# A change to a kernel

A Trainium2 kernel in raw Bass. Each change is traced through the code before it is run; then its result is given, and at the end why.

## The inputs

From the reference program:

~~~python
D_MODEL = 1024
BATCH = 1
SEQ = 512
DEPTH = 2
CHUNK = 64
Q_BLOCK = 128
N_BUCKETS = 32
MAX_DISTANCE = 128
EPS = 1e-6
A_HEADS = D_MODEL // 256
A_QK_DIM = 64
A_V_DIM = 2 * A_QK_DIM
A_WIDTH = A_HEADS * A_V_DIM
CONV_CH = D_MODEL // 2
CONV_WIDTH = 31
EVEN_IN = 3 * A_WIDTH + 2 * CONV_CH
GLA_HEADS = 4
GLA_KEY = D_MODEL // 2
GLA_VAL = D_MODEL
GLA_DK = GLA_KEY // GLA_HEADS
GLA_DV = GLA_VAL // GLA_HEADS
GATE_RANK = 16
GATE_TAU = 16.0
ODD_IN = 2 * GLA_KEY + 2 * GLA_VAL + GATE_RANK
PEER_HEADS = 8
N_KEYS = 128
N_EXPERTS = N_KEYS * N_KEYS
PEER_TOPK = 16
PEER_KEY_DIM = 256
PEER_HALF = PEER_KEY_DIM // 2
TOKEN_BLOCK = 128
kernel_name = "hybrid_diffattn_conformer_gla_peer"
_drawn_inputs = setup_inputs
def setup_inputs(seed: int = 0) -> dict:
    key = jax.random.key(seed)
    ks = iter(jax.random.split(key, 32))
    f32 = jnp.float32
    n_even = (DEPTH + 1) // 2
    n_odd = DEPTH // 2
    def nrm(shape, scale):
        return jax.random.normal(next(ks), shape, f32) * scale
    def gain(shape):
        return 1.0 + nrm(shape, 0.02)
    return {
        "x": nrm((BATCH, SEQ, D_MODEL), 1.0),
        "rel_bias": nrm((N_BUCKETS, A_HEADS), 0.1),
        "ln_mix": gain((DEPTH, D_MODEL)),
        "ln_ffn": gain((DEPTH, D_MODEL)),
        "even_w_in": nrm((n_even, D_MODEL, EVEN_IN), D_MODEL ** -0.5),
        "lam_q1": nrm((n_even, A_QK_DIM), 0.1),
        "lam_k1": nrm((n_even, A_QK_DIM), 0.1),
        "lam_q2": nrm((n_even, A_QK_DIM), 0.1),
        "lam_k2": nrm((n_even, A_QK_DIM), 0.1),
        "subln_g": gain((n_even, A_V_DIM)),
        "conv_w": nrm((n_even, CONV_WIDTH, CONV_CH), CONV_WIDTH ** -0.5),
        "conv_b": nrm((n_even, CONV_CH), 0.02),
        "conv_ln_g": gain((n_even, CONV_CH)),
        "conv_ln_b": nrm((n_even, CONV_CH), 0.02),
        "even_w_out": nrm((n_even, A_WIDTH + CONV_CH, D_MODEL), (A_WIDTH + CONV_CH) ** -0.5),
        "odd_w_in": nrm((n_odd, D_MODEL, ODD_IN), D_MODEL ** -0.5),
        "w_gate2": nrm((n_odd, GATE_RANK, GLA_KEY), GATE_RANK ** -0.5),
        "b_gate2": nrm((n_odd, GLA_KEY), 0.1),
        "gla_norm_g": gain((n_odd, GLA_DV)),
        "odd_w_out": nrm((n_odd, GLA_VAL, D_MODEL), GLA_VAL ** -0.5),
        "peer_w_query": nrm((DEPTH, D_MODEL, PEER_HEADS * PEER_KEY_DIM), D_MODEL ** -0.5),
        "peer_sub_keys": nrm((DEPTH, PEER_HEADS, 2, N_KEYS, PEER_HALF), PEER_HALF ** -0.5),
        "peer_u": nrm((DEPTH, N_EXPERTS, D_MODEL), D_MODEL ** -0.5),
        "peer_v": nrm((DEPTH, N_EXPERTS, D_MODEL), 0.25),
        "ln_final": gain((D_MODEL,)),
    }
def setup_inputs(seed=0):
    import zlib
    import numpy as np
    out = dict(_drawn_inputs(seed))
    spreads = {}
    factors = {'lam_q1': 63.302,
     'conv_ln_g': 2.825,
     'conv_ln_b': 3.035,
     'gla_norm_g': 14.551,
     'ln_final': 8.117,
     'ln_ffn': 3.034,
     'subln_g': 2.951}
    for name, (base, spread) in spreads.items():
        noise = np.random.default_rng([zlib.crc32(name.encode()), seed]).standard_normal(out[name].shape)
        drawn = base * np.exp(spread * noise) if base else spread * noise
        out[name] = __import__('jax').numpy.asarray(drawn.astype(out[name].dtype))
    for name, factor in factors.items():
        out[name] = (out[name] * factor).astype(out[name].dtype)
    return out
~~~

## The kernel

This version passes the check below. Parts that the changes do not touch are left out, as marked.

~~~python
import math
from contextlib import ExitStack
import numpy as np
import concourse.bass as bass
from concourse import mybir
F32 = mybir.dt.float32
BF16 = mybir.dt.bfloat16
U32 = mybir.dt.uint32
ALU = mybir.AluOpType
ACT = mybir.ActivationFunctionType
AX = mybir.AxisListType.X
P = 128
D = 1024
T = 512
KD = D // P
TT = T // P
EPS = 1e-6
HEADS = 4
DV = 128
QK = 64
CT = 4
TAPS = 31
LAM_INIT = 0.8 - 0.6 * math.exp(0.0)
NEG = -1e30
CHUNK = 64
# ... lines 26 to 32 stand in the diff
REL = 640
TPG = 4
NG = NK // TPG
# ... lines 36 to 38 left out
GT = 1
TD = T - GT * P
DT = TT - GT
# ... lines 42 to 50 left out
C_GAIN = 0
# ... lines 52 to 54 left out
C_LNG = C_CONVB + CT
C_LNB = C_LNG + CT
C_GLAG = C_LNB + CT
C_LAM = C_GLAG + 2
NCOL = C_LAM + 4
K_ID = 0
# ... lines 61 to 65 left out
A_RAW = 0
# ... lines 67 to 75 left out
def build(nc, x_d, cols_d, const_d, hot_d, relb_d, wmix_d, wz_d, wg2_d, wq_d, u_d, ur0_d, ur1_d, v0_d, v1_d,
# ... lines 77 to 82 left out
    with ExitStack() as ctx:
# ... lines 84 to 88 left out
        xnT = sb("xnT", [P, KD, T])
        xnh = sb("xnh", [P, KD, TD], BF16)
        xnl = sb("xnl", [P, KD, TD], BF16)
        cols = sb("cols", [P, NCOL])
        const = sb("const", [P, NCONST])
        iota_2 = sb("iota_2", [P, P, 2], BF16)
        zeros = sb("zeros", [P, T], BF16)
        epsc = sb("epsc", [P, 1])
# ... lines 97 to 101 left out
        std = sb("std", [P, TT])
        rstd = sb("rstd", [P, TT])
# ... lines 104 to 111 left out
        hss = sb("hss", [P, 16])
        hstd = sb("hstd", [P, 16])
        hrstd = sb("hrstd", [P, 16])
        dcy = sb("dcy", [P, HEADS, NCH])
        arena = sb("arena", [P, ARENA])
        ps = ctx.enter_context(nc.psum_tensor("ps", [P, 8, 512], F32))
# ... lines 118 to 129 left out
        ident = const[:, K_ID:K_ID + P]
# ... lines 131 to 134 left out
        wblk = [view(A_RAW + 4096 * s, KD, 512) for s in range(2)]
# ... lines 136 to 162 left out
        g_qT = view(8192, HEADS, T)
        g_k = view(10240, TT, 512)
        g_v = view(12288, TT, D)
        g_g = view(16384, TT, D)
        g_nla = view(20480, TT, 512)
        g_dec = view(22528, TT, 512)
        g_st = view(24576, NCH, HEADS, DVG)
        g_rl = view(24576, TT, 512)
        g_ab = view(26624, TT, 512)
        g_oT = view(32768, KD, T)
        g_z = view(36864, T)
        g_w2 = view(37376, T)
# ... lines 175 to 211 left out
        f_g = view(0, D)
        f_y = view(4096, TT, D)
        consts_in = sem("consts_in")
        x_in = [sem(f"x_in{tt}") for tt in range(TT)]
        lnf_in = sem("lnf_in")
        wg2_in = sem("wg2_in")
# ... lines 218 to 221 left out
        w_in = [sem(f"w_in{s}") for s in range(2)]
# ... lines 223 to 225 left out
        pool_prep = sem("pool_prep")
        norm_std = sem("norm_std")
        xs_ready = sem("xs_ready")
        xt_done = sem("xt_done")
        xt_low = sem("xt_low")
        xt_high = sem("xt_high")
        xn_split = sem("xn_split")
        p_done = sem("p_done")
        p_free = sem("p_free")
        o_done = sem("o_done")
        o_free = sem("o_free")
        tr_done = sem("tr_done")
        tr_free = sem("tr_free")
# ... lines 239 to 258 left out
        hstd_ready = sem("hstd_ready")
        heads_ready = sem("heads_ready")
        lg_abs = sem("lg_abs")
        nla_ready = sem("nla_ready")
        kdec_ready = sem("kdec_ready")
        kv_done = sem("kv_done")
        st_ready = sem("st_ready")
# ... lines 266 to 300 left out
        out_done = sem("out_done")
        block = ctx.enter_context(nc.Block())
        NB0, NB1 = 7, 9
# ... lines 304 to 316 stand in the diff
                sp.dma_start(x[:, tt], x_d[tt * P:(tt + 1) * P]).then_inc(x_in[tt], 16)
            x_load(0)
            sp.dma_start(const[:], const_d).then_inc(consts_in, 16)
            sp.dma_start(cols[:], cols_d).then_inc(consts_in, 16)
# ... lines 321 to 323 left out
            x_load(2)
            x_load(3)
            def block_load(b):
# ... lines 327 to 333 stand in the diff
            def peer_loads(L):
                T0, G0 = STREAM * L, 2 * NG * L
                def head_load(h):
                    sp.wait_ge(s_done, h + (PH * L + 1))
                    sp.dma_start(qk_w, wq_d[L, h]).then_inc(wq_in, 16)
                if L == 0:
                    sp.wait_ge(p_done, U0)
                else:
                    sp.wait_ge(kdec_ready, TT)
# ... lines 343 to 348 left out
                def stream_load(src, g, s):
                    sp.wait_ge(hi_ready, T0 + TPG * (g - 1))
                    sp.wait_ge(lo_ready, T0 + TPG * (g - 1))
                    sp.dma_start(rawf[s], src).then_inc(raw_in[s], 16)
# ... lines 353 to 381 left out
            skewed = bass.AP(skew_d.tensor, P - 1, [[REL - 1, P], [P * REL, HEADS], [1, T]])
# ... lines 383 to 386 left out
            sp.wait_ge(hi_ready, STREAM)
            sp.wait_ge(lo_ready, STREAM)
            block_load(NB0)
# ... lines 390 to 396 stand in the diff
            sp.wait_ge(hi_ready, 2 * STREAM)
            sp.wait_ge(lo_ready, 2 * STREAM)
            sp.dma_start(f_g, lnf_d).then_inc(lnf_in, 16)
            for tt in range(TT):
                sp.wait_ge(xs_ready, 4 * TT + tt + 1)
                sp.dma_start(out_d[tt * P:(tt + 1) * P], f_y[:, tt]).then_inc(y_out, 16)
            sp.wait_ge(y_out, 16 * TT)
        @block.gpsimd
        def _(pool):
            pool.memset(m_up[:, :, 0:TAPS - 1], 0.0).then_inc(pool_prep, 1)
# ... lines 407 to 412 left out
                at = bass.IndirectOffsetOnAxis(ap=eidx[:, g % P:g % P + 1], axis=0)
                pool.indirect_dma_start(ring[n % NBUF], None, ur_d[L] if g < P else vr_d[L], at).then_inc(gat_in[n % NBUF], 16)
            for g in range(2 * P):
# ... lines 416 to 422 stand in the diff
        def _(act):
            act.sem_inc(g_read, 2)
# ... lines 425 to 431 left out
            def norm_tile(k, tt):
                if k == 0:
                    act.wait_ge(x_in[tt], 16)
                else:
                    act.wait_ge(x_new, TT * (k - 1) + tt + 1)
                act.activation((m_xs if k == 0 else xs)[:, tt], x[:, tt], ACT.Square, accum_out=ss[:, tt:tt + 1])
                act.drain()
                act.activation(std[:, tt:tt + 1], ss[:, tt:tt + 1], ACT.Sqrt, bias=epsc[:], scale=1.0 / D).then_inc(norm_std, 1)
            def norm_low(k, tt):
                act.wait_ge(xt_done, 2 * (TT * k + tt) + 1)
                for kd in range(KD // 2):
                    last = act.activation(xnT[:, kd, tt * P:(tt + 1) * P], ps[:, turn_bank(k, tt), kd * P:(kd + 1) * P], ACT.Copy,
                                          scale=cols[:, C_GAIN + KD * k + kd:C_GAIN + KD * k + kd + 1])
                last.then_inc(xt_low, 1)
# ... lines 446 to 451 left out
            unit = [0]
            def unit_out(dst, func=ACT.Copy, scale=1.0, rows=P):
                j = unit[0]
                unit[0] += 1
                act.wait_ge(p_done, j + 1)
                act.activation(dst, ps[0:rows, j % 2], func, scale=scale).then_inc(p_free, 1)
            def mixer0():
# ... lines 459 to 476 left out
                def exps(u):
                    act.wait_ge(nm_ready, u + 1)
                    n = P * (u // HEADS + 1)
                    for s in range(2):
                        act.activation(m_e[u % 3][:, s, 0:n], m_e[u % 3][:, s, 0:n], ACT.Exp, scale=-1.0,
                                       bias=nmax[:, u, s:s + 1], accum_out=esum[:, u, s:s + 1]).then_inc(e_ready, 1)
                def evac(u):
# ... lines 484 to 487 left out
                    act.activation(m_pT[:, u % 2, 0:n], ps[:, 6, 0:n], ACT.Copy).then_inc(pt_out, 1)
# ... lines 489 to 494 left out
                def heads_root(at):
                    act.drain()
                    act.activation(hstd[:, at], hss[:, at], ACT.Sqrt, bias=epsc[:], scale=1.0 / DV).then_inc(hstd_ready, 1)
                exps(0)
                for u in range(16):
# ... lines 500 to 504 left out
                    if u == 3:
                        j = unit[0]
                        unit[0] += 1
                        act.wait_ge(p_done, j + 1)
                        act.activation(m_std, ps[:, j % 2], ACT.Sqrt, bias=epsc[:], scale=1.0 / (CT * P)).then_inc(cstd_ready, 1)
                        act.drain().then_inc(p_free, 1)
                    if u == 4:
                        unit_out(m_v[:, 1])
                    if u == 6:
                        for ct in range(CT):
                            act.wait_ge(cn_ready, ct + 1)
                            act.activation(m_cat[:, CT + ct], m_y[:, ct], ACT.Silu, bias=cols[:, C_LNB + ct:C_LNB + ct + 1],
                                           scale=cols[:, C_LNG + ct:C_LNG + ct + 1]).then_inc(conv_out, 1)
# ... lines 518 to 530 left out
                heads_root(slice(12, 16))
                for tt in range(TT):
                    act.wait_ge(tr_done, tt + 1)
                    act.activation(m_cat[:, 0:HEADS, tt * P:(tt + 1) * P], ps[:, 2 + tt].rearrange("p (h t) -> p h t", h=HEADS),
# ... lines 535 to 541 stand in the diff
                    act.wait_ge(p_done, j + 1)
                    act.activation(g_rl[:, tt], ps[:, j % 2], ACT.Relu, scale=-1.0)
                    act.activation(g_ab[:, tt], ps[:, j % 2], ACT.Abs).then_inc(p_free, 1)
                act.drain()
# ... lines 546 to 552 stand in the diff
                j = unit[0]
                unit[0] += 1
                act.wait_ge(p_done, j + 1)
                act.activation(dcy[:].rearrange("p h c -> p (h c)"), ps[:, j % 2, 0:HEADS * NCH], ACT.Exp,
                               scale=-1.0 / TAU).then_inc(p_free, 1)
                for tt in range(TT):
                    unit_out(g_k[:, tt])
# ... lines 560 to 575 stand in the diff
                if first is not None:
                    act.wait_ge(raw_in[s // TPG], first)
                act.wait_ge(tile_used, n + 1)
                act.activation(hi[:, s], raw[s // TPG][:, s % TPG], ACT.Copy).then_inc(hi_ready, 1)
            def peer(L):
# ... lines 581 to 604 left out
                def queries_out(h):
                    act.wait_ge(q_done, h + (PH * L + 1))
                    act.activation(qT.rearrange("p a b -> p (a b)"), ps[:, 2:4].rearrange("p a b -> p (a b)"),
                                   ACT.Copy).then_inc(q_out, 1)
                def scores_out(h):
                    act.wait_ge(s_done, h + (PH * L + 2))
                    act.wait_ge(topk_done, h + (PH * L + 1))
                    act.activation(sc.rearrange("p a s n -> p (a s n)"), ps[:, 4:6].rearrange("p a b -> p (a b)"),
                                   ACT.Copy).then_inc(s_out, 1)
                def gates_out(b):
# ... lines 615 to 618 left out
                    act.activation(gst[c % 2].rearrange("p g (q t) -> p (g q) t", q=TPG)[:, :, (b % 4) * BT:(b % 4 + 1) * BT],
                                   ps[:, at:at + 2].rearrange("p a (t n) -> p n (a t)", t=4),
                                   ACT.Copy).then_inc(g_read, 1)
# ... lines 622 to 664 left out
        def _(dve):
# ... lines 666 to 675 left out
            def norm_tile(k, tt):
                dve.wait_ge(norm_std, TT * k + tt + 1)
                dve.reciprocal(rstd[:, tt:tt + 1], std[:, tt:tt + 1])
                dve.drain()
                dve.tensor_scalar((m_xs if k == 0 else xs)[:, tt], x[:, tt], rstd[:, tt:tt + 1], None, ALU.mult).then_inc(xs_ready, 1)
            def norm_high(k, tt):
                dve.wait_ge(xt_done, 2 * (TT * k + tt) + 2)
                for kd in range(KD // 2, KD):
                    at = (kd - KD // 2) * P
                    last = dve.tensor_scalar(xnT[:, kd, tt * P:(tt + 1) * P], ps[:, turn_bank(k, tt) + 1, at:at + P],
                                             cols[:, C_GAIN + KD * k + kd:C_GAIN + KD * k + kd + 1], None, ALU.mult)
                last.then_inc(xt_high, 1)
            def norm_split(k, tt):
                norm_high(k, tt)
                if tt >= GT:
                    dve.wait_ge(xt_low, TT * k + tt + 1)
                    src, at = xnT[:, :, tt * P:(tt + 1) * P], slice((tt - GT) * P, (tt - GT + 1) * P)
# ... lines 693 to 697 left out
            def project_out(m):
                for tt in range(TT):
                    for dh in range(2):
                        j = outs[0]
                        outs[0] += 1
                        dve.wait_ge(o_done, j + 1)
                        xp = x[:, tt, dh * 512:(dh + 1) * 512]
                        dve.tensor_tensor(xp, xp, ps[:, j % 2], ALU.add).then_inc(o_free, 1)
                        if tt and dh == 0:
                            norm_split(2 * m + 1, tt - 1)
                    dve.drain().then_inc(x_new, 1)
                    norm_tile(2 * m + 1, tt)
            def mixer0():
# ... lines 711 to 755 left out
                def combine(u):
# ... lines 757 to 763 left out
                    dve.scalar_tensor_tensor(e1, e2, ratio[:, u:u + 1], e1, ALU.mult, ALU.add).then_inc(p_ready, 1)
                def values_out(u):
                    dve.wait_ge(ao_done, u + 1)
                    dve.tensor_scalar(m_ao[:, u // HEADS, (u % HEADS) * DV:(u % HEADS + 1) * DV], ps[:, 7, 0:DV],
                                      einv[:, u, 0:1], None, ALU.mult).then_inc(ao_out, 1)
                def scale_heads(tt):
                    for h in range(HEADS):
                        u = HEADS * tt + h
                        a = m_ao[:, tt, h * DV:(h + 1) * DV]
                        dve.tensor_scalar(a, a, hrstd[:, u:u + 1], None, ALU.mult).then_inc(heads_ready, 1)
                logits(0)
                logits(1)
                for u in range(16):
                    combine(u)
                    if u == 0:
                        dve.wait_ge(st_done, 1)
                        for ct in range(CT):
                            dve.scalar_tensor_tensor(m_y[:, ct], ps[:, 7], -1.0 / (CT * P), m_y[:, ct],
                                                     ALU.mult, ALU.add).then_inc(yc_ready, 1)
# ... lines 783 to 792 left out
                    if u == 5:
                        for ct in range(CT):
                            dve.tensor_tensor(m_y[:, ct], m_y[:, ct], m_rs, ALU.mult).then_inc(cn_ready, 1)
                values_out(14)
                dve.wait_ge(hstd_ready, 1)
# ... lines 798 to 801 left out
                scale_heads(1)
                scale_heads(2)
                dve.wait_ge(hstd_ready, 2)
                dve.reciprocal(hrstd[:, 12:16], hstd[:, 12:16])
                dve.drain()
                scale_heads(3)
                project_out(0)
            def mixer1():
                dve.wait_ge(lg_abs, 1)
                dve.tensor_tensor(g_nla, g_rl, g_ab, ALU.add).then_inc(nla_ready, 1)
# ... lines 812 to 846 stand in the diff
            def split_lo(n, s, first):
                if first is not None:
                    dve.wait_ge(raw_in[s // TPG], first)
                dve.wait_ge(hi_ready, n + 1)
                dve.tensor_tensor(lo[:, s], raw[s // TPG][:, s % TPG], hi[:, s], ALU.subtract).then_inc(lo_ready, 1)
            def peer(L):
# ... lines 853 to 877 left out
                def sums(count):
                    for _ in range(count):
                        if taken[0] < 2 * P:
                            row, g = taken_in()
                            dve.scalar_tensor_tensor(x[:, 0], row, cf[:, g:g + 1], x[:, 0], ALU.mult, ALU.add).then_inc(gat_free, 1)
# ... lines 883 to 988 left out
                def hots(b):
# ... lines 990 to 996 left out
                    dve.tensor_tensor(hot[1], hot[1], along(2, b), ALU.mult).then_inc(oh_ready, 1)
                def scale(k):
# ... lines 999 to 1030 left out
                for k in range(NG):
# ... lines 1032 to 1043 left out
                    else:
                        if k == HG_GROUP:
                            assert taken[0] == P
                            dve.wait_ge(hg_act, L + 1)
                            dve.tensor_tensor(cf, hg, gt[:, 0], ALU.mult)
                            dve.drain()
# ... lines 1050 to 1077 stand in the diff
            peer(1)
        @block.tensor
        def _(pe):
# ... lines 1081 to 1083 left out
            unit = [0]
            outs = [0]
            def turned(k, tt):
                if k == 0 and tt == 3:
                    pe.wait_ge(xt_low, TT * k + 1)
                    pe.wait_ge(xt_high, TT * k + 1)
                if k % 2 and tt >= 2:
                    pe.wait_ge(xt_low, TT * k + tt - 1)
                    pe.wait_ge(xt_high, TT * k + tt - 1)
                pe.wait_ge(xs_ready, TT * k + tt + 1)
                for kd in range(KD):
                    at = kd % (KD // 2) * P
                    last = pe.transpose(ps[:, turn_bank(k, tt) + kd // (KD // 2), at:at + P],
                                        (m_xs if k == 0 else xs)[:, tt, kd * P:(kd + 1) * P], ident)
                    if kd % (KD // 2) == KD // 2 - 1:
                        last.then_inc(xt_done, 1)
            def all_turned(k):
                pe.wait_ge(xt_low, TT * (k + 1))
                pe.wait_ge(xt_high, TT * (k + 1))
            def arrived(b):
                pe.wait_ge(w_in[b % 2], 16 * (b // 2 + 1))
            def unit_bank():
                j = unit[0]
                unit[0] += 1
                if j >= 2:
                    pe.wait_ge(p_free, j - 1)
                return ps[:, j % 2]
            def by_columns(b, c, cols_of=P):
                arrived(b)
                bank = unit_bank()
                at = slice(c * P, c * P + cols_of)
                for kd in range(KD):
                    last = pe.matmul(bank[0:cols_of], wblk[b % 2][:, kd, at], xnT[:, kd], start=kd == 0, stop=kd == KD - 1)
                last.then_inc(p_done, 1)
            def by_tokens(b, tt):
                arrived(b)
                bank = unit_bank()
                at = slice(tt * P, (tt + 1) * P)
# ... lines 1122 to 1128 stand in the diff
                    for dh in range(2):
                        b = b0 + dh
                        j = outs[0]
                        outs[0] += 1
                        if j >= 2:
                            pe.wait_ge(o_free, j - 1)
                        at = slice(tt * P, (tt + 1) * P)
                        for n, (kd, done, count) in enumerate(order):
                            if tt == 0 and n < begun:
                                continue
                            if dh == 0 and count[tt]:
                                pe.wait_ge(done, count[tt])
                            last = pe.matmul(ps[:, j % 2], src[:, kd, at], wblk[b % 2][:, kd], start=n == 0, stop=n == KD - 1)
# ... lines 1142 to 1150 stand in the diff
                pe.matmul(ps[:, 1, 256:258], ones[0:QK], lamp[:], start=True, stop=True).then_inc(setup_mm, 1)
                pe.wait_ge(hot_in, 16)
                pe.matmul(ps[:, 0], relb8[:].rearrange("p h j -> p (h j)"), m_hot[0:32, 0:512], start=True, stop=True)
                pe.matmul(ps[:, 1, 0:REL - 512], relb8[:].rearrange("p h j -> p (h j)"), m_hot[0:32, 512:REL], start=True, stop=True).then_inc(setup_mm, 1)
                for tt in range(TT):
                    turned(0, tt)
                all_turned(0)
# ... lines 1158 to 1166 left out
                pe.wait_ge(p_free, 16)
# ... lines 1168 to 1185 left out
                def values(u):
                    i, h = u // HEADS, u % HEADS
                    pe.wait_ge(pt_out, u + 1)
                    if u == 0:
                        pe.wait_ge(yc_ready, CT)
                    else:
                        pe.wait_ge(ao_out, u)
                    if h == 0:
                        pe.wait_ge(p_free, (17, 19, 20, 21)[i])
# ... lines 1195 to 1198 left out
                def v_part(bank, tt, first, count):
# ... lines 1200 to 1202 left out
                    if first + count == KD:
                        last.then_inc(p_done, 1)
# ... lines 1205 to 1211 left out
                def heads(tt):
                    for h in range(HEADS):
                        pe.wait_ge(heads_ready, HEADS * tt + h + 1)
                        last = pe.transpose(ps[:, 2 + tt, h * P:(h + 1) * P], m_ao[:, tt, h * DV:(h + 1) * DV], ident)
                    last.then_inc(tr_done, 1)
# ... lines 1217 to 1227 left out
                for u in range(16):
# ... lines 1229 to 1233 left out
                    if u == 1:
                        bank = unit_bank()
# ... lines 1236 to 1238 left out
                        last.then_inc(p_done, 1)
# ... lines 1240 to 1255 left out
                    if u == 11:
                        pe.wait_ge(p_free, U0)
# ... lines 1258 to 1262 left out
                heads(0)
                heads(1)
                def other_heads():
# ... lines 1266 to 1283 stand in the diff
                    bank = unit_bank()
                    pe.matmul(bank, const[:, K_SFX:K_SFX + P], g_nla[:, tt], start=True, stop=True).then_inc(p_done, 1)
                bank = unit_bank()
                for h in range(HEADS):
                    for tt in range(TT):
# ... lines 1289 to 1313 stand in the diff
                        for c in range(2):
                            at = slice(c * CHUNK, (c + 1) * CHUNK)
                            last = pe.matmul(ps[at, 4 + 2 * (tt % 2) + h // 2, (h % 2) * DVG:(h % 2 + 1) * DVG],
# ... lines 1317 to 1330 stand in the diff
                    for kd in range(KD):
                        last = pe.matmul(ps[:, 2 + s, at], wq[:, kd, s * P:(s + 1) * P], xnT[:, kd, at],
                                         start=kd == 0, stop=kd == KD - 1)
                    return last
                halves = slice(0, T // 2), slice(T // 2, T)
                pe.wait_ge(wq_in, 16 * (PH * L + 1))
                pe.wait_ge(xt_low, TT * (2 * L + 1) + 2)
                pe.wait_ge(xt_high, TT * (2 * L + 1) + 2)
                queries(0, halves[0])
                turned(2 * L + 1, TT - 1)
# ... lines 1341 to 1343 left out
                queries(1, halves[1]).then_inc(q_done, 1)
                pe.wait_ge(xn_split, DT * (L + 1))
# ... lines 1346 to 1421 left out
                def group(i, s):
                    pe.wait_ge(clo_ready, i * 2 + (NG * L + s + 3))
                    for q in range(TPG):
# ... lines 1425 to 1427 left out
                        for tt in range(DT):
                            last = products(s, q, tt, False)
                        last.then_inc(tile_used, 1)
                def last_group():
                    pe.wait_ge(clo_ready, NG * (L + 1) + 2)
                    pe.wait_ge(hi_ready, T0 + STREAM)
                    pe.wait_ge(lo_ready, T0 + STREAM)
                    for tt in range(DT):
                        for q in range(TPG):
# ... lines 1437 to 1451 stand in the diff
                group(NG // 2 - 1, 0)
                last_group()
# ... lines 1454 to 1457 left out
def kernel(**inputs):
    import concourse.bacc as bacc
    from concourse.bass_utils import run_bass_kernel_spmd
    def arr(name):
        return np.ascontiguousarray(inputs[name])
# ... lines 1463 to 1470 left out
    cols = np.concatenate([
# ... lines 1472 to 1477 left out
    s, t = np.arange(P)[:, None], np.arange(P)[None, :]
    const = np.concatenate([
        np.eye(P), np.tile(np.arange(P), (P, 1)), (s > t) & (s // CHUNK == t // CHUNK), np.ones((P, P)),
        s // CHUNK == np.arange(2)[None, :]], axis=1).astype(f32)
    rel = np.arange(REL) - (T - 1)
    far = np.abs(rel)
    large = 8 + (np.log(np.maximum(far, 1).astype(f32) / f32(8)) / f32(math.log(16.0)) * f32(8)).astype(np.int32)
    bucket = np.where(rel > 0, 16, 0) + np.where(far < 8, far, np.minimum(large, 15))
    hot = (np.arange(32)[:, None] == bucket[None, :]).astype(f32)
    w_in, w_odd = arr("even_w_in")[0], arr("odd_w_in")[0]
# ... lines 1488 to 1495 stand in the diff
    u = arr("peer_u").reshape(2, NK, NG, TPG, KD, P).transpose(0, 2, 5, 3, 4, 1).reshape(2, NG, P, TPG * D)
    v0, v1 = arr("peer_v").reshape(2, NK, NG, TPG * D)
    ur0, ur1 = arr("peer_u")
    gffn = np.broadcast_to(arr("ln_ffn")[:, None], (2, P, D))
    lnf = np.broadcast_to(arr("ln_final"), (P, D))
    nc = bacc.Bacc("TRN2", target_bir_lowering=False, num_devices=1)
    arrays, aps = {}, []
    for name, a in dict(x=arr("x")[0], cols=cols, const=const, hot=hot, relb=arr("rel_bias"), wmix=wmix, wz=wz,
                        wg2=wg2, wq=wq, u=u, ur0=ur0, ur1=ur1, v0=v0, v1=v1,
# ... lines 1505 to 1512 left out
~~~

## The check

Each version is built for the chip and then run in the instruction-level simulator with its race detector on. The run must end, and the outputs must be finite and agree with the reference within bounds. A version can fail by a data race, a semaphore race, a deadlock, NaN or inf, wrong values, a read of memory that it has not written, or a refusal by the build. The simulator fills memory that was never written with NaN and refuses most reads of bytes that still belong to an earlier tile. The race detector takes semaphore waits and drains, with what follows from them, as order. Queue order serves between TensorE's matmuls and transposes, except in the row-tile case below; on another engine it does not order a compute instruction's write after an earlier compute instruction's read, whatever the distance. It also counts as data races, when nothing orders them, two engines on one PSUM bank and 32-partition quadrant, reads included; two matmuls from different row tiles of one tiling mode into one bank and quadrant; and two Pool instructions in which different Q7 cores both read or both write the same 16 partitions, the cores being counted from each operand's start partition. A wait on an engine's compute instruction covers its earlier compute instructions. Most reads of SBUF or PSUM bytes last written under another tensor's name are refused, padding included.

## Change 1, to the kernel above

~~~diff
--- before.py
+++ after.py
@@ -26,7 +26,9 @@
 NCH = T // CHUNK
 DVG = 256
 RANK = 16
+ZR = 32
 TAU = 16.0
+GLA_KEYS = 512
 PH = 8
 TOPK = 16
 NK = 128
@@ -304,13 +306,15 @@
         Z_BLOCK = NB0
         U0 = 21
         CONST_DMAS = 16 * 3
-        ends = [4, 8, 12, 16, U0, None, None] + [U0 + n for n in (1, 9, 18, 22, 26, 30, 34)]
+        ends = [4, 8, 12, 16, U0, None, None] + [U0 + n for n in (3, 9, 18, 22, 26, 30, 34)]
         used_at = [(p_done, n) for n in ends] + [(o_done, 12), (o_done, 16)]
         used_at[5:7] = [(o_done, 4), (o_done, 8)]
         def turn_bank(k, tt):
             if k == 2:
                 return 2 * tt
             return 4 + 2 * (tt % 2) if k % 2 else 2 + 2 * (tt % 3)
+        def turn_heads(tt):
+            return 6 if tt == TT - 1 else 2
         @block.sync
         def _(sp):
             def x_load(tt):
@@ -327,7 +331,7 @@
                 if b >= 2:
                     sp.wait_ge(*used_at[b - 2])
                 if b == Z_BLOCK:
-                    sp.dma_start(wblk[b % 2][:, :, 0:RANK], wz_d).then_inc(w_in[b % 2], 16)
+                    sp.dma_start(wblk[b % 2][:, :, 0:ZR], wz_d).then_inc(w_in[b % 2], 16)
                 else:
                     n = b if b < Z_BLOCK else b - 1
                     sp.dma_start(wblk[b % 2], wmix_d[n]).then_inc(w_in[b % 2], 16)
@@ -390,7 +394,7 @@
             block_load(NB0 + 1)
             sp.wait_ge(tile_used, STREAM + RING)
             sp.wait_ge(pool_prep, 2)
-            sp.dma_start(g_w2[0:RANK + 1], wg2_d).then_inc(wg2_in, 16)
+            sp.dma_start(g_w2, wg2_d).then_inc(wg2_in, 16)
             for b in range(NB0 + 2, NB0 + NB1):
                 block_load(b)
             peer_loads(1)
@@ -416,7 +420,7 @@
                 gather(0, g)
             pool.wait_ge(tile_used, STREAM + RING)
             pool.wait_ge(gat_free, 2 * P)
-            pool.memset(g_z[0:RANK + 1], 1.0).then_inc(pool_prep, 1)
+            pool.memset(g_z, 0.0).then_inc(pool_prep, 1)
             for g in range(2 * P):
                 gather(1, g)
         @block.scalar
@@ -535,7 +539,13 @@
                                    ACT.Copy, scale=subg[:, 0:1]).then_inc(tr_free, 1)
             def mixer1():
                 norm(2)
-                unit_out(g_z[0:RANK], rows=RANK)
+                for h in range(2):
+                    unit_out(g_qT[:, h], scale=float(P) ** -0.5)
+                j = unit[0]
+                unit[0] += 1
+                act.wait_ge(p_done, j + 1)
+                act.wait_ge(pool_prep, 2)
+                act.activation(g_z, ps[:, j % 2], ACT.Identity, bias=ident[:, RANK:RANK + 1]).then_inc(p_free, 1)
                 for tt in range(TT):
                     j = unit[0]
                     unit[0] += 1
@@ -546,7 +556,7 @@
                 act.activation(g_ab, g_ab, ACT.Exp, scale=-1.0)
                 act.drain()
                 act.activation(g_ab, g_ab, ACT.Ln, bias=1.0).then_inc(lg_abs, 1)
-                for h in range(HEADS):
+                for h in range(2, HEADS):
                     unit_out(g_qT[:, h], scale=float(P) ** -0.5)
                 for tt in range(TT):
                     unit_out(g_dec[:, tt], ACT.Exp, scale=-1.0 / TAU)
@@ -560,16 +570,38 @@
                 for b in range(2):
                     for tt in range(TT):
                         unit_out(g_v[:, tt, b * 512:(b + 1) * 512])
-                for b in range(2):
-                    for tt in range(TT):
-                        unit_out(g_g[:, tt, b * 512:(b + 1) * 512], ACT.Silu)
-                for tt in range(TT):
+                def squares(tt):
                     act.wait_ge(go_done, tt + 1)
                     for h in range(HEADS):
                         act.activation(g_junk, ps[:, 4 + 2 * (tt % 2) + h // 2, (h % 2) * DVG:(h % 2 + 1) * DVG],
                                        ACT.Square, accum_out=hss[:, tt * HEADS + h:tt * HEADS + h + 1]).then_inc(go_ss, 1)
                         act.drain()
-                act.activation(hstd[:], hss[:], ACT.Sqrt, bias=epsc[:], scale=1.0 / DVG).then_inc(hstd_ready, 1)
+                def heads_root(pair):
+                    at = slice(2 * HEADS * pair, 2 * HEADS * (pair + 1))
+                    act.activation(hstd[:, at], hss[:, at], ACT.Sqrt, bias=epsc[:], scale=1.0 / DVG).then_inc(hstd_ready, 1)
+                def heads_out(tt):
+                    act.wait_ge(tr_done, TT + tt + 1)
+                    src = ps[:, turn_heads(tt) + 1].rearrange("p (a b t) -> p a b t", a=2, b=2)
+                    dst = g_oT[:, KD // 2:KD, tt * P:(tt + 1) * P].rearrange("p (a b) t -> p a b t", b=2)
+                    for b in range(2):
+                        last = act.activation(dst[:, :, b], src[:, :, b], ACT.Copy, scale=cols[:, C_GLAG + b:C_GLAG + b + 1])
+                    last.then_inc(tr_free, 1)
+                for n in range(2 * TT):
+                    b, tt = n // TT, n % TT
+                    unit_out(g_g[:, tt, b * 512:(b + 1) * 512], ACT.Silu)
+                    if n == 1:
+                        squares(0)
+                    if n == 2:
+                        squares(1)
+                    if n == 5:
+                        heads_root(0)
+                        squares(2)
+                    if n == 6:
+                        squares(3)
+                        heads_out(0)
+                heads_root(1)
+                for tt in range(1, TT):
+                    heads_out(tt)
             def arrival(L, n):
                 return 16 * (16 * 2 * L + n // RING + 1 - (L + 1) * (n % RING == 0))
             def split_hi(n, s, first):
@@ -812,35 +844,54 @@
                 for tt in range(TT):
                     dve.wait_ge(p_free, U0 + 1 + TT + HEADS + TT + 1 + tt + 1)
                     dve.tensor_tensor(g_k[:, tt], g_k[:, tt], g_dec[:, tt], ALU.mult).then_inc(kdec_ready, 1)
-                for c in range(NCH):
-                    for h in range(HEADS):
-                        n = c * 2 + h // 2
-                        dve.wait_ge(kv_done, n + 1)
-                        kv = ps[:, 2 + n % 2, (h % 2) * DVG:(h % 2 + 1) * DVG]
-                        if c == 0:
-                            dve.tensor_copy(g_st[:, c, h], kv).then_inc(st_ready, 1)
-                        else:
-                            dve.wait_ge(st_ready, HEADS * (c - 1) + h + 1)
-                            dve.scalar_tensor_tensor(g_st[:, c, h], g_st[:, c - 1, h], dcy[:, h, c:c + 1], kv,
-                                                     ALU.mult, ALU.add).then_inc(st_ready, 1)
-                for tt in range(TT):
+                def states(n):
+                    hp, i = n // TT, n % TT
+                    dve.wait_ge(kv_done, n + 1)
+                    for c in (2 * i, 2 * i + 1):
+                        for h in (2 * hp, 2 * hp + 1):
+                            kv = ps[:, 2 + c % 2, (h % 2) * DVG:(h % 2 + 1) * DVG]
+                            if c == 0:
+                                dve.tensor_copy(g_st[:, c, h], kv).then_inc(st_ready, 1)
+                            else:
+                                dve.wait_ge(st_ready, 4 * n + h % 2 + (1 if c % 2 else -1))
+                                dve.scalar_tensor_tensor(g_st[:, c, h], g_st[:, c - 1, h], dcy[:, h, c:c + 1], kv,
+                                                         ALU.mult, ALU.add).then_inc(st_ready, 1)
+                def gated_heads(tt):
                     dve.wait_ge(go_ss, HEADS * (tt + 1))
-                    dve.wait_ge(p_free, U0 + 1 + TT + HEADS + TT + 1 + TT + 2 * TT + 2 * TT)
+                    dve.wait_ge(p_free, U0 + 1 + TT + HEADS + TT + 1 + TT + 2 * TT + TT + tt + 1)
                     for b in range(2):
                         g = g_g[:, tt, b * 512:(b + 1) * 512]
                         dve.tensor_tensor(g, g, ps[:, 4 + 2 * (tt % 2) + b], ALU.mult).then_inc(go_out, 1)
-                dve.wait_ge(hstd_ready, 3)
-                dve.reciprocal(hrstd[:], hstd[:])
-                dve.drain()
-                for tt in range(TT):
+                def scale_heads(tt):
+                    if tt % 2 == 0:
+                        at = slice(HEADS * tt, HEADS * (tt + 2))
+                        dve.wait_ge(hstd_ready, 3 + tt // 2)
+                        dve.reciprocal(hrstd[:, at], hstd[:, at])
+                    dve.drain()
                     for h in range(HEADS):
                         g = g_g[:, tt, h * DVG:(h + 1) * DVG]
                         dve.tensor_scalar(g, g, hrstd[:, tt * HEADS + h:tt * HEADS + h + 1], None,
                                           ALU.mult).then_inc(heads_ready, 1)
-                for kd in range(KD):
-                    dve.wait_ge(tr_done, HEADS + kd + 1)
-                    dve.tensor_scalar(g_oT[:, kd], ps[:, 2 + kd % 2], cols[:, C_GLAG + kd % 2:C_GLAG + kd % 2 + 1], None,
-                                      ALU.mult).then_inc(tr_free, 1)
+                def heads_out(tt):
+                    dve.wait_ge(tr_done, TT + tt + 1)
+                    src = ps[:, turn_heads(tt)].rearrange("p (a b t) -> p a b t", a=2, b=2)
+                    dst = g_oT[:, 0:KD // 2, tt * P:(tt + 1) * P].rearrange("p (a b) t -> p a b t", b=2)
+                    for b in range(2):
+                        last = dve.tensor_scalar(dst[:, :, b], src[:, :, b], cols[:, C_GLAG + b:C_GLAG + b + 1], None, ALU.mult)
+                    last.then_inc(tr_free, 1)
+                for n in range(2 * TT):
+                    states(n)
+                gated_heads(0)
+                gated_heads(1)
+                scale_heads(0)
+                scale_heads(1)
+                gated_heads(2)
+                heads_out(0)
+                gated_heads(3)
+                scale_heads(2)
+                scale_heads(3)
+                for tt in range(1, TT):
+                    heads_out(tt)
                 project_out(1)
             def arrival(L, n):
                 return 16 * (16 * 2 * L + n // RING + 1 - (L + 1) * (n % RING == 0))
@@ -1050,28 +1101,30 @@
                         sums(4)
                 assert taken[0] == 2 * P
                 dve.drain().then_inc(x_new, 1)
+                if L == 0:
+                    norm_tile(2, 0)
                 for tt in range(GT, TT):
                     dve.wait_ge(out_done, DT * L + tt)
                     xp = x[:, tt].rearrange("p (a b) -> p a b", a=2)
                     dve.tensor_tensor(xp, xp, ps[:, 2 * tt:2 * tt + 2], ALU.add).then_inc(x_new, 1)
                     dve.drain()
-                    closing(L, tt - 1)
-                closing(L, TT - 1)
-            def closing(L, tt):
+                    if L == 0:
+                        norm_high(2, tt - 1)
+                        norm_tile(2, tt)
+                    else:
+                        closing(tt - 1)
                 if L == 0:
-                    norm_tile(2, tt)
-                    if tt:
-                        norm_high(2, tt - 1)
-                    if tt == TT - 1:
-                        norm_high(2, tt)
+                    norm_high(2, TT - 1)
                 else:
-                    dve.wait_ge(norm_std, 4 * TT + tt + 1)
-                    dve.reciprocal(rstd[:, tt:tt + 1], std[:, tt:tt + 1])
-                    if tt == 0:
-                        dve.wait_ge(lnf_in, 16)
-                    dve.drain()
-                    dve.scalar_tensor_tensor(f_y[:, tt], x[:, tt], rstd[:, tt:tt + 1], f_g, ALU.mult,
-                                             ALU.mult).then_inc(xs_ready, 1)
+                    closing(TT - 1)
+            def closing(tt):
+                dve.wait_ge(norm_std, 4 * TT + tt + 1)
+                dve.reciprocal(rstd[:, tt:tt + 1], std[:, tt:tt + 1])
+                if tt == 0:
+                    dve.wait_ge(lnf_in, 16)
+                dve.drain()
+                dve.scalar_tensor_tensor(f_y[:, tt], x[:, tt], rstd[:, tt:tt + 1], f_g, ALU.mult,
+                                         ALU.mult).then_inc(xs_ready, 1)
             mixer0()
             peer(0)
             mixer1()
@@ -1122,7 +1175,7 @@
                 for kd in range(KD):
                     last = pe.matmul(bank, xnT[:, kd, at], wblk[b % 2][:, kd], start=kd == 0, stop=kd == KD - 1)
                 last.then_inc(p_done, 1)
-            def project_out(m, b0, src, order, begun=0, between=None):
+            def project_out(m, b0, src, order, between, begun=0):
                 for dh in range(2):
                     arrived(b0 + dh)
                 for tt in range(TT):
@@ -1142,9 +1195,9 @@
                         last.then_inc(o_done, 1)
                         if tt and dh == 0:
                             if tt == 1:
-                                pe.wait_ge(tr_free, HEADS + KD * m)
+                                pe.wait_ge(tr_free, HEADS + 2 * TT * m)
                             turned(2 * m + 1, tt - 1)
-                    if tt == 0 and between:
+                    if tt == 0:
                         between()
             def mixer0():
                 pe.wait_ge(prep, 1)
@@ -1266,18 +1319,37 @@
                     heads(2)
                     heads(3)
                 project_out(0, 5, m_cat, [(CT + ct, conv_out, (ct + 1, 0, 0, 0)) for ct in range(CT)]
-                            + [(h, tr_free, (1, 2, 4, 4)) for h in range(HEADS)], begun=CT, between=other_heads)
+                            + [(h, tr_free, (1, 2, 4, 4)) for h in range(HEADS)], other_heads, begun=CT)
             def mixer1():
-                b = Z_BLOCK
-                pe.wait_ge(pool_prep, 2)
-                by_columns(b, 0, RANK)
+                b = Z_BLOCK + 1
+                def q_half(bank, h, at):
+                    for kd in range(KD):
+                        last = pe.matmul(bank[:, at], wblk[b % 2][:, kd, h * P:(h + 1) * P], xnT[:, kd, at],
+                                         start=kd == 0, stop=kd == KD - 1)
+                    return last
+                halves = slice(0, T // 2), slice(T // 2, T)
+                pe.wait_ge(xt_low, TT * 2 + 2)
+                pe.wait_ge(xt_high, TT * 2 + 2)
+                arrived(b)
+                q_banks = unit_bank(), unit_bank()
+                q_half(q_banks[0], 0, halves[0])
+                turned(2, TT - 1)
+                q_half(q_banks[1], 1, halves[0])
+                all_turned(2)
+                for h in range(2):
+                    q_half(q_banks[h], h, halves[1]).then_inc(p_done, 1)
+                arrived(Z_BLOCK)
+                bank = unit_bank()
+                for kd in range(KD):
+                    at = slice(kd % 4 * ZR, (kd % 4 + 1) * ZR)
+                    last = pe.matmul(bank[at], wblk[Z_BLOCK % 2][:, kd, 0:ZR], xnT[:, kd], start=kd < 4, stop=kd >= 4)
+                last.then_inc(p_done, 1)
                 pe.wait_ge(p_free, unit[0])
                 pe.wait_ge(wg2_in, 16)
                 for tt in range(TT):
                     bank = unit_bank()
-                    pe.matmul(bank, g_z[0:RANK + 1, tt * P:(tt + 1) * P], g_w2[0:RANK + 1], start=True, stop=True).then_inc(p_done, 1)
-                b += 1
-                for h in range(HEADS):
+                    pe.matmul(bank, g_z[:, tt * P:(tt + 1) * P], g_w2, start=True, stop=True).then_inc(p_done, 1)
+                for h in range(2, HEADS):
                     by_columns(b, h)
                 pe.wait_ge(nla_ready, 1)
                 for tt in range(TT):
@@ -1289,25 +1361,21 @@
                         last = pe.matmul(bank[:, h * NCH + 2 * tt:h * NCH + 2 * tt + 2], g_nla[:, tt, h * P:(h + 1) * P],
                                          const[:, K_IND:K_IND + 2], start=True, stop=True)
                 last.then_inc(p_done, 1)
-                for _ in range(5):
-                    b += 1
-                    for tt in range(TT):
-                        by_tokens(b, tt)
-                pe.wait_ge(p_free, unit[0])
-                pe.wait_ge(kdec_ready, TT)
-                for c in range(NCH):
-                    at = slice((c % 2) * CHUNK, (c % 2 + 1) * CHUNK)
-                    for hp in range(2):
-                        n = 2 * c + hp
-                        if n >= 2:
-                            pe.wait_ge(st_ready, 2 * (n - 1))
-                        for h in (2 * hp, 2 * hp + 1):
-                            last = pe.matmul(ps[:, 2 + n % 2, (h % 2) * DVG:(h % 2 + 1) * DVG],
-                                             g_k[at, c // 2, h * P:(h + 1) * P], g_v[at, c // 2, h * DVG:(h + 1) * DVG],
+                def chunk_sums(n):
+                    hp, i = n // TT, n % TT
+                    if n:
+                        pe.wait_ge(st_ready, 4 * n)
+                    else:
+                        pe.wait_ge(kdec_ready, TT)
+                    for h in (2 * hp, 2 * hp + 1):
+                        for c in (2 * i, 2 * i + 1):
+                            at = slice(c % 2 * CHUNK, (c % 2 + 1) * CHUNK)
+                            last = pe.matmul(ps[:, 2 + c % 2, (h % 2) * DVG:(h % 2 + 1) * DVG],
+                                             g_k[at, i, h * P:(h + 1) * P], g_v[at, i, h * DVG:(h + 1) * DVG],
                                              start=True, stop=True)
-                        last.then_inc(kv_done, 1)
-                for tt in range(TT):
-                    pe.wait_ge(st_ready, HEADS * 2 * (tt + 1))
+                    last.then_inc(kv_done, 1)
+                def readout(tt):
+                    pe.wait_ge(st_ready, 4 * (TT + tt + 1))
                     if tt >= 2:
                         pe.wait_ge(go_out, 2 * (tt - 1))
                     for h in range(HEADS):
@@ -1317,14 +1385,42 @@
                                              g_qT[:, h, tt * P + c * CHUNK:tt * P + (c + 1) * CHUNK], g_st[:, 2 * tt + c, h],
                                              start=True, stop=True)
                     last.then_inc(go_done, 1)
-                for kd in range(KD):
-                    for tt in range(TT):
-                        pe.wait_ge(heads_ready, 16 + HEADS * tt + kd // 2 + 1)
-                        if kd >= 2 and tt == 0:
-                            pe.wait_ge(tr_free, HEADS + kd - 1)
-                        last = pe.transpose(ps[:, 2 + kd % 2, tt * P:(tt + 1) * P], g_g[:, tt, kd * P:(kd + 1) * P], ident)
+                def heads(tt):
+                    pe.wait_ge(heads_ready, 16 + HEADS * (tt + 1))
+                    if tt == 1 or tt == 2:
+                        pe.wait_ge(tr_free, HEADS + 2 * tt)
+                    for kd in range(KD):
+                        at = kd % (KD // 2) * P
+                        last = pe.transpose(ps[:, turn_heads(tt) + kd // (KD // 2), at:at + P], g_g[:, tt, kd * P:(kd + 1) * P], ident)
                     last.then_inc(tr_done, 1)
-                project_out(1, b + 1, g_oT, [(kd, tr_free, (HEADS + kd + 1, 0, 0, 0)) for kd in range(KD)])
+                for tt in range(TT):
+                    by_tokens(b + 1, tt)
+                for tt in range(TT):
+                    by_tokens(b + 2, tt)
+                for tt in range(TT):
+                    by_tokens(b + 3, tt)
+                    if tt == 0:
+                        pe.wait_ge(p_free, U0 + 14 + TT + TT)
+                    chunk_sums(tt)
+                for tt in range(TT):
+                    by_tokens(b + 4, tt)
+                    if tt == 0:
+                        pe.wait_ge(p_free, U0 + 14 + TT + 2 * TT)
+                    chunk_sums(TT + tt)
+                    if 1 <= tt < 3:
+                        readout(tt - 1)
+                for tt in range(TT):
+                    by_tokens(b + 5, tt)
+                    if 1 <= tt < 3:
+                        readout(tt + 1)
+                    if tt == 2:
+                        heads(0)
+                heads(1)
+                def other_heads():
+                    heads(2)
+                    heads(3)
+                project_out(1, b + 6, g_oT, [(kd, tr_free, (6, 8, 12, 12) if kd == 0 else (0, 0, 0, 0)) for kd in range(KD)],
+                            other_heads)
             def peer(L):
                 T0 = STREAM * L
                 def queries(s, at):
@@ -1437,15 +1533,11 @@
                             last = products(1, q, tt, q == TPG - 1)
                             if tt == DT - 1:
                                 last.then_inc(tile_used, 1)
-                        if tt < DT - 1:
-                            pe.drain().then_inc(out_done, 1)
-                        if tt == 1 and L == 0:
-                            turned(2, 0)
-                    pe.drain().then_inc(out_done, 1)
-                    if L == 0:
-                        for tt in range(GT, TT):
+                            if L == 0 and tt == 0 and q == 1:
+                                turned(2, 0)
+                        pe.drain().then_inc(out_done, 1)
+                        if L == 0 and tt:
                             turned(2, tt)
-                        all_turned(2)
                 with pe.Fori(0, NG // 2 - 1) as i:
                     for s in range(2):
                         group(i, s)
@@ -1488,8 +1580,12 @@
     glu = w_in[:, 1536:].reshape(D, 2, 2, 2 * P).transpose(0, 2, 1, 3).reshape(D, -1)
     wmix = np.concatenate([blocks(glu), blocks(w_in[:, :1536]), blocks(arr("even_w_out")[0]),
                            blocks(w_odd[:, :3072]), blocks(arr("odd_w_out")[0])])
-    wz = w_odd[:, 3072:].reshape(KD, P, RANK).transpose(1, 0, 2)
-    wg2 = np.concatenate([arr("w_gate2")[0], arr("b_gate2")])
+    wz = np.zeros((P, KD, ZR), f32)
+    wz[:, :, 0:RANK] = w_odd[:, 3072:].reshape(KD, P, RANK).transpose(1, 0, 2)
+    wg2 = np.zeros((P, GLA_KEYS), f32)
+    for g in range(P // ZR):
+        wg2[ZR * g:ZR * g + RANK] = arr("w_gate2")[0]
+    wg2[RANK] = arr("b_gate2")[0]
     wq = arr("peer_w_query").reshape(2, KD, P, PH, 2 * P).transpose(0, 3, 2, 1, 4).reshape(2, PH, P, -1)
     sk = arr("peer_sub_keys").transpose(0, 1, 4, 2, 3).reshape(2, PH, P, -1)
     wq = np.concatenate([wq, sk], axis=3)
~~~

### Trace

1. Hunks in order.
 - Constants: `ZR = 32`, `GLA_KEYS = 512`.
 - `ends`: the z block now ends at U0+3; `turn_heads` gives bank 2, or 6 for the last tile.
 - SP: wz fills 32 columns and wg2 all of `g_w2`.
 - Pool: `g_z` memset to 0.0 on 128 partitions.
 - ACT mixer1: two q units, then z with an Identity bias; gate units interleaved with `squares`, `heads_root` and `heads_out`.
 - DVE mixer1: `states`, `gated_heads`, `scale_heads` and `heads_out`; peer's closing is reshaped.
 - PE: `between` becomes required; mixer1 is rewritten. The old `pe.wait_ge(p_free, unit[0])` after the projections is gone. `turned(2, *)` moves.
 - Host: padded wz and wg2.

2. Is z still right? Matmul kd writes `bank[at]` with `at = kd%4*32`, start for kd 0..3, accumulating for 4..7. Each zero region is one bank and one 32-partition quadrant (the Trainium skill's PSUM page), so the four groups are independent. `wg2` repeats `w_gate2` at rows 32g..32g+15, so K=128 sums the four partials. Row 16 of the product is zero and `ident[:, 16:17]` adds 1 there, meeting `wg2[RANK]`, the bias. Other padding is zero. ACT waits `pool_prep` 2 before overwriting the memset. Values hold.

3. Unit counts. q0, q1, z make 3; gates 7; q2, q3 9; suffix sums 13; decay 14; k 18; v 22 and 26; g 30 and 34. These match `ends` and `used_at`: block 9 replaces z after U0+3, block 10 replaces q after U0+9. ACT follows the same order. PE indices are j=21..54.

4. Do the early q halves collide with turn banks? Units 21 and 22 use banks 1 and 0; `turned(2,0)` used banks 0 and 1. PE waits for `xt_low` and `xt_high` 10, which is tiles 0 and 1 read out. `turned(2,3)` goes to 6, 7. The second halves start a new group in other columns of the bank after the first finished; only bits clear. Sound.

5. Can the end of peer(0) deadlock? `turned(2,0)` inside tt=0 needs `xs_ready` 9, from DVE `norm_tile(2,0)` after `x_new` and ACT's norm. x tile 0 comes from the gathers, before any `out_done` wait, so the printed lines form no cycle. Then out_done 1 lets DVE add tile 1, take high(0), norm tile 1; PE's `turned(2,1)` and `turned(2,2)` follow after out_done 2 and 3. Banks 2, 3 are rewritten only after DVE's add, through `xs_ready`. ACT's norm body is left out. L=1 keeps closing(0..3).

6. Chunk sums. Rows 0..63 (even c) always write bank 2, rows 64..127 (odd c) bank 3, so row tiles never share a bank here. n=0 waits `kdec_ready` 4 and p_free U0+22 (v heads 0, 1); n=4 waits U0+26 (v heads 2, 3). n>0 waits `st_ready` 4n, so the last four reads are done. DVE's own wait for odd c is 4n+h%2+1, exactly the even c of the same head; for even c it is 4n+h%2-1, the odd c of n-1. At n=4, c=0 copies. Readout tt waits 4(5+tt): 20, 24, 28, 32; right.

7. Heads and turns. DVE gating of tt waits p_free U0+31+tt, i.e. ACT's n=4+tt, the second half of `g_g`. `hstd_ready` 3 and 4 follow mixer0's 2. `heads(1)` waits tr_free 6, both readers of tile 0; neither engine can reach tile 1 earlier, since that needs `tr_done` 6. `heads(3)` goes to 6, 7 without a tr_free wait, so one engine may run ahead, but project_out waits 12 for tiles 2 and 3. Banks 6, 7 were read by `gated_heads(3)`, before heads_ready 32.

8. Progress in that stretch: ACT n=5 waits go_done 3, PE's readout(2) waits go_out 2, and DVE gated(0) needs p_free U0+31, already given. ACT n=6 does squares(3), then waits tr_done 5; PE heads(0) needs heads_ready 20 from DVE `scale_heads(0)`, which needs `hstd_ready` 3, given at n=5. It advances.

9. With the old `p_free, unit[0]` wait removed, what guards banks 0 and 1 at the handover to project_out? The last unit is `by_tokens(b + 5, 3)`, j=54, bank 0. ACT reads it at n=7, as `unit_out(g_g[:, 3, 512:1024], ACT.Silu)`, and increments p_free to 55. project_out(1) begins with outs j=8, `ps[:, j % 2]`, bank 0 again, then j=9, bank 1.

10. The PE waits between those two writes:
 - `heads(1)`: heads_ready 24, from `scale_heads(1)`, which DVE issues before gated(2) and gated(3); and tr_free 6.
 - tr_free 6 is ACT's and DVE's `heads_out(0)`. ACT issues `heads_out(0)` at n=6, before the n=7 unit_out. DVE issues it before `gated_heads(3)`, the only waiter on p_free U0+34.
 - `arrived(14)` and `arrived(15)`: the loads wait p_done U0+30 and U0+34. That is PE's own completion, not ACT's read.
 - `pe.wait_ge(o_free, j - 1)`: 7 and 8, both met by mixer0's DVE adds.
 - tr_free 6 again for kd 0.

 None covers p_free 55. The matmul with start=True into bank 0 is therefore unordered with ACT's Silu read of bank 0. Only the loop in by_tokens waits p_free, through `unit_bank`, and project_out never calls it.

11. Does anything later order it in time? `heads(2)` waits heads_ready 28, after gated(3), but `between()` runs after both dh of tt=0. If the index parity were other, the dh=1 matmul would hit the same bank with no better wait. The Trainium skill says the hardware does not arbitrate PSUM access by two engines to one bank and quadrant. The block 15 load usually takes long enough for ACT to finish, so values may look right, yet the detector counts only waits and drains.

12. Forecast: counts, values and progress all close on the printed lines. The missing order between ACT's last Silu read of bank 0 and the first output-projection matmul holds on every schedule, so a data race on PSUM should be reported.

Verdict before the run: it fails with a data race (chance of passing: 5 in 100).

### Result

The version failed with a data race.

~~~text
PsumBankConflict: PSUM bank conflict (core 0): PE WRITE(ps) and the earlier Activation READ(ps) both use PSUM bank 0, partitions 0-31, and nothing orders them: the earlier instruction is Activation instruction #759 and engine PE is only synchronized with Activation instructions through #758.
Prior Instruction I-4166 : ACT Activation wait:S[p_done]>=55 out=[dt.float32@arena_set+19968:[[39808, 128], [1, 512]]] in=[dt.float32@ps_set:[[4096, 128], [1, 512]], 0, 1, 0] func=ActivationFunctionType.Silu  update:S[p_free]++1
Current Instruction I-14167 :  PE Matmult wait:S[tr_free]>=6 out=[dt.float32@ps_set:[[4096, 128], [1, 512]]] in=[dt.float32@arena_set:[[39808, 128], [1, 512]], dt.float32@arena_set+32768:[[39808, 128], [1, 128]]] start_tensor_calc=True stop_tensor_calc=False tile_size=(128, 128) tile_position=(0, 0) 
~~~

## Trying a fix

Steps 9 to 11 found this fault. The message's Activation #759, with `p_done` >= 55, is unit j=54's Silu read of bank 0; PE's `tr_free` >= 6 matmul opens `project_out(1)` there. The repair can supply `p_free` 55, which `unit[0]` equals after `heads(1)`; one wait covers both unit banks.

~~~diff
--- before.py
+++ after.py
@@ -1417,4 +1417,5 @@
                         heads(0)
                 heads(1)
+                pe.wait_ge(p_free, unit[0])
                 def other_heads():
                     heads(2)
~~~

The wait orders every unit read of banks 0 and 1 before the output projection writes them. It should not deadlock: `by_tokens(b + 5, 3)` gives `p_done` 55, `heads(0)` releases ACT's `heads_out(0)`, and the last `unit_out` needs nothing from `project_out`. The count is 3+4+2+4+1+12+8 more than 21, or 55. The remaining risk is a later fault, or one in left-out peer code, that the early stop hid. Chance of passing: 87 in 100.

The patched version passed the check.

The run bears out the missing order: with `p_free` 55 waited for, the check passes. The patched version was not run on a chip. The patch cures the fault. It gives up only PE's start on bank 0 before the last Silu read has ended, which is the race itself; the interleaving stays. The same wait directly before `project_out(1, ...)` would serve too, since PE issues nothing between the two places.

## Why change 1 failed

The check counts two engines on one PSUM bank and quadrant as a race unless waits or drains order them. Before the change, `pe.wait_ge(p_free, unit[0])` after the projections gave that order. The Trainium skill's PSUM page says the hardware neither arbitrates nor stalls, so on a chip an overlap could give wrong reads and end in a collision error (not run).

The trace in hindsight. Steps 9 to 11 decided it: the removed wait, the last reader of the bank, and an increment raised too early. One false step: step 10, "Only the loop in by_tokens waits p_free, through `unit_bank`". `by_columns` calls `unit_bank` too, and mixer1 has direct waits, `p_free, unit[0]` before the gates and U0+22 and U0+26 before `chunk_sums`. None reaches 55, so the finding stands. Step 11's "usually takes long enough" for the block 15 load is a guess. Step 5 rested partly on ACT's left-out norm body; the passing run of the patched version settles its progress doubts in the simulator only.

To carry over. When a change deletes a full wait between two users of the same PSUM banks and interleaves their work, list the last reader of each bank and find the surviving order, direct or through another engine, from the end of that read to the next write; an earlier increment by the same engine, or the writer's own completion count, does not cover it.
